# A change to a kernel

A Trainium2 kernel in Tile. Each change is traced through the code before it is run; then its result is given, and at the end why.

## The inputs

From the reference program:

~~~python
D_MODEL = 1024
BATCH = 1
SEQ = 256
DEPTH = 2
N_META = 16
HG_HEADS = 8
HG_DK = 128
HG_DV = D_MODEL // HG_HEADS
HG_DIM_K = HG_HEADS * HG_DK
HG_DIM_V = HG_HEADS * HG_DV
CHUNK = 16
PAD_FRONT = (-N_META) % CHUNK
CONV_DIM = D_MODEL
CONV_WIDTH = 31
D_FF = 2816
N_EXPERTS = 8
TOP_K = 2
D_FF_EXPERT = 3584
N_DENSE = (DEPTH + 1) // 2
N_MOE = DEPTH // 2
DN_ALPHA = (2 * DEPTH) ** 0.25
DN_BETA = (8 * DEPTH) ** -0.25
LN_EPS = 1e-5
RMS_EPS = 1e-6
OFF_Q = 0
OFF_F = OFF_Q + HG_DIM_K
OFF_I = OFF_F + HG_DIM_K
OFF_OG = OFF_I + HG_DIM_V
OFF_CV = OFF_OG + HG_DIM_V
OFF_CG = OFF_CV + CONV_DIM
OFF_GA = OFF_CG + CONV_DIM
OFF_GB = OFF_GA + D_MODEL
IN_COLS = OFF_GB + D_MODEL
kernel_name = "hgrn2_conformer_gated_moe_deepnorm"
~~~

The reference program's inputs, by name, type and shape:

~~~text
x: float32 [1, 256, 1024]
meta_tokens: float32 [16, 1024]
ln_in_g: float32 [1024]
ln_in_b: float32 [1024]
w_in: float32 [2, 1024, 8192]
lower_bounds: float32 [2, 1024]
hg_norm_g: float32 [2, 1024]
w_hg_out: float32 [2, 1024, 1024]
conv_w: float32 [2, 31, 1024]
conv_b: float32 [2, 1024]
conv_ln_g: float32 [2, 1024]
conv_ln_b: float32 [2, 1024]
w_conv_out: float32 [2, 1024, 1024]
w_out: float32 [2, 1024, 1024]
ln1_g: float32 [2, 1024]
ln1_b: float32 [2, 1024]
ffn_w_gate: float32 [1, 1024, 2816]
ffn_w_up: float32 [1, 1024, 2816]
ffn_w_down: float32 [1, 2816, 1024]
moe_router: float32 [1, 1024, 8]
moe_w_gate: float32 [1, 8, 1024, 3584]
moe_w_up: float32 [1, 8, 1024, 3584]
moe_w_down: float32 [1, 8, 3584, 1024]
ln2_g: float32 [2, 1024]
ln2_b: float32 [2, 1024]
~~~

## The kernel

This version passes the check below. Parts that the changes do not touch are left out, as marked.

~~~python
from contextlib import ExitStack
import concourse.bass as bass
import concourse.tile as tile
from concourse import mybir
from concourse.masks import make_identity
F32 = mybir.dt.float32
F32R = mybir.dt.float32r
I32 = mybir.dt.int32
U8 = mybir.dt.uint8
AF = mybir.ActivationFunctionType
ALU = mybir.AluOpType
AX = mybir.AxisListType
PSUM = bass.MemoryType.PSUM
P = 128
D = 1024
KB = D // P
NM = 16
S = 256
T = NM + S
# ... lines 20 to 23 left out
NE = 8
FFE = 3584
# ... lines 26 to 29 left out
CW = 256
CAP = 128
VECS = ["ln_in_g", "ln_in_b", "lower_bounds", "hg_norm_g", "conv_b", "conv_ln_g", "conv_ln_b",
        "ln1_g", "ln1_b", "ln2_g", "ln2_b"]
def f32(ap):
    return ap.bitcast(F32)
# ... lines 36 to 58 left out
    def activation(self, out, in_, func, **k):
        need = self.SETS.get(func)
        if need and need != self.now:
            self.eng.preload_act_table_set(need)
            self.now = need
        return self.eng.activation(out, in_, func, **k)
class Trunk:
    def __init__(self, ctx, tc, I, out, dbg=None):
        self.ctx, self.tc, self.nc, self.I, self.out = ctx, tc, tc.nc, I, out
        self.dbg = dbg or {}
        pool = lambda name, bufs, **k: ctx.enter_context(tc.tile_pool(name=name, bufs=bufs, **k))
# ... lines 70 to 72 left out
        self.hs = pool("halves", 17)
        self.tp = pool("temps", 6)
        self.sp = pool("small", 2)
        self.dp = tc.tile_pool(name="mixer", bufs=1)
        self.mp = None
        self.ps = pool("psum", 3, space=PSUM)
# ... lines 79 to 81 left out
        self.stream, self.fill, self.pend = [], [], []
        self.t_pe = self.t_dve = 0.0
        self.V = Priced(self.nc.vector, self)
        self.A = Tables(self.nc.scalar)
    def name(self, s="t"):
        self.n += 1
        return f"{s}{self.n}"
    def half(self, n, dt=F32, nm="hs", k=4):
        return self.hs.tile([P, k, n], dt, tag="hs", name=self.name(nm))
    def wide(self, n):
        return self.hs.tile([P, 4, n], F32, tag="wide", name=self.name("wide"), bufs=2)
    def halves(self, n, dt=F32, nm="hs"):
        return Halves([self.half(n, dt, nm), self.half(n, dt, nm)])
    def tmp(self, shape, dt=F32):
        return self.tp.tile(shape, dt, tag="tmp", name=self.name("tmp"))
    def mm(self, shape=(P, 512)):
        return self.ps.tile(list(shape), F32, tag="mm", name=self.name("mm"))
    def ca(self, shape=(P, 512)):
        return self.pc.tile(list(shape), F32, tag="ca", name=self.name("ca"))
    def st(self, shape=(P, 512)):
        return self.pst.tile(list(shape), F32, tag="st", name=self.name("st"))
    def pump(self):
        if self.stream:
            try:
                next(self.stream[0])
            except StopIteration:
                self.stream.pop(0)
        self.t_dve = max(self.t_dve, self.t_pe - 6.0)
        while self.fill and self.t_dve < self.t_pe:
            try:
                next(self.fill[0])
            except StopIteration:
                self.fill.pop(0)
    def drain(self, fill=True):
        while self.stream:
            try:
                next(self.stream[0])
            except StopIteration:
                self.stream.pop(0)
        while fill and self.fill:
            try:
                next(self.fill[0])
            except StopIteration:
                self.fill.pop(0)
    def flush(self):
        pend, self.pend = self.pend, []
        for f in pend:
            f()
# ... lines 130 to 132 left out
    def dumph(self, name, hv, n, lo=None):
        if name in self.dbg:
            for i in range(2):
# ... lines 136 to 138 left out
                if lo is not None:
                    self.nc.vector.tensor_tensor(t, a, f32(lo.t[i]), op=ALU.add)
# ... lines 141 to 143 left out
    def split(self, hi, lo, src, eng=None):
        self.A.activation(hi, src, AF.Copy)
        (eng or self.V).tensor_tensor(lo, src, f32(hi), op=ALU.subtract)
    def plan(self):
        I = self.I
# ... lines 149 to 151 left out
        def layer(l):
            wi = I["w_in"][l]
            mat = {n: (wi, i * D) for i, n in enumerate(["Q", "F", "I", "OG", "CV", "CG", "GA", "GB"])}
            mat["CO"], mat["HO"], mat["WO"] = [(I[n][l], 0) for n in ("w_conv_out", "w_hg_out", "w_out")]
            for n, j in self.order:
                w, c = mat[n]
                u.append(cols(w, c + j * CW))
# ... lines 159 to 163 left out
        for j in range(FF // CW):
            u.append(cols(I["ffn_w_gate"][0], j * CW))
            u.append(cols(I["ffn_w_up"][0], j * CW))
        wd = I["ffn_w_down"][0]
        for c in range(4):
            for a, b in ((0, 8), (8, 16), (16, 22)):
                u.append(wd[a * P:b * P, c * CW:(c + 1) * CW].rearrange("(k p) n -> p k n", p=P))
# ... lines 171 to 175 left out
    def load_ahead(self, upto):
        while len(self.loaded) < min(upto, len(self.units)):
            src = self.units[len(self.loaded)]
            t = self.rawp.tile([P, 2048], F32, tag="raw", name=self.name("raw"))
            k, n = src.shape[1], src.shape[2]
            v = t[:, :k * n].rearrange("p (k n) -> p k n", k=k)
            self.nc.sync.dma_start(v, src)
            self.loaded.append((t, k, n))
    def prep(self, upto):
        while len(self.ready) < min(upto, len(self.units)):
# ... lines 186 to 193 left out
            self.ready.append([a[:, :m].rearrange("p (k n) -> p k n", k=k) for a in (hi, lo)])
# ... lines 195 to 202 left out
    def gemm(self, x, lo, n, evac, psums=None, start=True, stop=True, kmap=None, kouter=False):
# ... lines 204 to 207 left out
        ps = psums or [self.mm((P, n)) for _ in range(2)]
        its = [(i, c) for i in range(k) for c in range(2)] if kouter else [(i, c) for c in range(2) for i in range(k)]
        for j, (i, c) in enumerate(its):
            xh, xl = x[0].blk(kmap[i], lo, lo + n), x[1].blk(kmap[i], lo, lo + n)
            a = slice(c * P, (c + 1) * P)
            first, last = start and i == 0, stop and i == k - 1
            nc.tensor.matmul(ps[c], whi[:, i, a], xh, start=first, stop=False)
            nc.tensor.matmul(ps[c], whi[:, i, a], xl, start=False, stop=False)
            nc.tensor.matmul(ps[c], wlo[:, i, a], xh, start=False, stop=last)
            self.t_pe += 3 * n * 0.000427
            if j == k - 1:
                self.flush()
# ... lines 220 to 222 left out
        if evac:
            self.pend.append(lambda: evac(ps))
        return ps
    def consts(self):
        nc, cp, I = self.nc, self.cp, self.I
        self.ident = cp.tile([P, P], F32, name="ident")
        make_identity(nc, self.ident)
        self.ones = cp.tile([P, P], F32, name="ones")
        nc.vector.memset(self.ones, 1.0 / D)
# ... lines 232 to 236 left out
    def level_masks(self):
        nc, cp = self.nc, self.cp
        self.masks = {}
        for h in (0, 1, 2, 4, 8, 16, 32, 64):
            f = self.tmp([P, P])
            if h == 0:
                nc.vector.tensor_copy(f, self.ident)
# ... lines 244 to 255 left out
    def params(self):
        nc, cp, I = self.nc, self.cp, self.I
        rows = self.tmp([P, P])
# ... lines 259 to 273 left out
        pt = self.st()
        nc.tensor.transpose(pt[:, :P], rows, self.ident)
        self.cols = cp.tile([P, P], F32, name="cols")
        nc.vector.tensor_copy(self.cols, pt[:, :P])
        self.cw = []
        for l in range(2):
            a = I["conv_w"][l].rearrange("j (b p) -> (j b) p", p=P)
            t0, t1 = self.tmp([P, P]), self.tmp([P, P])
            nc.scalar.dma_start(t0, a[0:P])
            nc.scalar.dma_start(t1[:120], a[P:248])
            pt = self.st()
            nc.tensor.transpose(pt[:, 0:P], t0, self.ident)
            nc.tensor.transpose(pt[:, P:248], t1[:120], self.ident[:120, :120])
            c = cp.tile([P, TAPS, KB], F32, name=f"cw{l}")
            nc.vector.tensor_copy(c.rearrange("p j b -> p (j b)"), pt[:, :248])
            self.cw.append(c)
    def col(self, nm, b, l=0):
        i = self.colix[nm] + l * KB + b
        return self.cols[:, i:i + 1]
    def lower_bound(self):
# ... lines 294 to 303 left out
        v.tensor_tensor(s, e0, e1, op=ALU.add)
        v.reciprocal(s, s)
        v.tensor_tensor(p0, e0, s, op=ALU.mult)
        v.tensor_tensor(e1, e1, s, op=ALU.mult)
        v.tensor_tensor(lb, p0, e1, op=ALU.add)
# ... lines 309 to 311 left out
        v.tensor_tensor(z, lb, has, op=ALU.mult)
        v.tensor_scalar(m, has, -1.0, 1.0, op0=ALU.mult, op1=ALU.add)
        v.tensor_tensor(z, z, m, op=ALU.add)
        self.A.activation(z, z, AF.Ln)
        v.tensor_scalar(m, m, -1e30, None, op0=ALU.mult)
        v.tensor_tensor(c[:, 0, :], z, m, op=ALU.add)
        v.tensor_scalar(c[:, 1, :], lb, -1.0, 1.0, op0=ALU.mult, op1=ALU.add)
# ... lines 319 to 325 left out
    def tok_stats(self, t, k):
        nc = self.nc
        st = self.sp.tile([P, 2, 6], F32, tag="bst", name=self.name("bst"))
        for c in range(2):
            nc.vector.bn_stats(st[:k, c, :], t[:k, c * 512:(c + 1) * 512])
        mv = self.sp.tile([P, 2], F32, tag="bmv", name=self.name("bmv"))
        nc.vector.bn_aggr(mv[:k], st[:k].rearrange("p c s -> p (c s)"))
        return mv, self.rstd_col(mv, k)
    def load_tokens(self):
        nc, I = self.nc, self.I
        x, m = I["x"][0], I["meta_tokens"]
        self.xt = []
        for i, (a, k) in enumerate(((0, 128), (128, 128), (256, 16))):
            t = self.hs.tile([P, D], F32, tag="hs", name=self.name("xt"))
# ... lines 340 to 344 left out
            self.xt.append((t, a, k))
    def input_norm(self):
        nc = self.nc
        for t, a, k in self.xt:
            mv, r = self.tok_stats(t, k)
            nc.vector.tensor_scalar(t[:k], t[:k], mv[:k, 0:1], r[:k], op0=ALU.subtract, op1=ALU.mult)
        hi, lo = self.halves(T, F32R, "h_hi"), self.halves(T, F32R, "h_lo")
        for b in range(KB):
            pt = self.mm((P, T))
            for t, a, k in self.xt:
                nc.tensor.transpose(pt[:, a:a + k], t[:k, b * P:(b + 1) * P], self.ident[:k, :k])
            f = self.tmp([P, T])
            nc.vector.tensor_scalar(f, pt, self.col("ln_in_g", b), self.col("ln_in_b", b),
                                    op0=ALU.mult, op1=ALU.add)
            self.split(hi.blk(b), lo.blk(b), f)
        return hi, lo
    def norm_sums(self, s, r, first, eng=None):
        nc = self.nc
        s1, s2 = s
        if first:
            self.A.activation(s1, r, AF.Copy)
            self.A.activation(s2, r, AF.Square)
        else:
            q = self.tmp(list(r.shape))
            self.A.activation(q, r, AF.Square)
            eng = eng or self.V
            eng.tensor_tensor(s1, s1, r, op=ALU.add)
            eng.tensor_tensor(s2, s2, q, op=ALU.add)
    def new_sums(self, n):
        t = self.tp.tile([P, 2, n], F32, tag="sums", name=self.name("sums"), bufs=1)
        return t[:, 0, :], t[:, 1, :]
    def norm_stats(self, s, n):
        nc = self.nc
        mu, e2 = self.st((P, n)), self.st((P, n))
        nc.tensor.matmul(mu, self.ones, s[0], start=True, stop=True)
        nc.tensor.matmul(e2, self.ones, s[1], start=True, stop=True)
        v = self.tmp([P, n])
# ... lines 382 to 384 left out
        rs = self.tp.tile([P, n], F32, tag="rstd", name=self.name("rstd"), bufs=1)
        self.A.activation(v, v, AF.Ln, bias=self.eps[:, 0:1])
        self.A.activation(rs, v, AF.Exp, scale=-0.5)
        return mu, rs
    def normed(self, r, mu, rs):
        t = self.tmp(list(r.shape))
        self.V.tensor_tensor(t, r, mu, op=ALU.subtract)
        self.V.tensor_tensor(t, t, rs, op=ALU.mult)
        return t
    def post_norm(self, r, s, g, b):
# ... lines 395 to 397 left out
        for i in range(KB):
            t = self.normed(r.blk(i), mu, rs)
            f = self.tmp([P, T])
# ... lines 401 to 403 left out
    def residual(self, r, h, ps, i, s):
        t = self.tmp([P, T])
        self.V.scalar_tensor_tensor(t, f32(h[1].blk(i)), ALPHA, ps, op0=ALU.mult, op1=ALU.add)
        self.V.scalar_tensor_tensor(r.blk(i), f32(h[0].blk(i)), ALPHA, t, op0=ALU.mult, op1=ALU.add)
        self.norm_sums(s, r.blk(i), i == 0)
    def conv(self, l, u, ready, s, t0, n, out):
        nc = self.nc
        cw = self.cw[l]
        for j in range(4):
# ... lines 413 to 415 left out
            acc = [self.st((P, n)) for _ in range(2)]
            for tap in range(TAPS):
                for c in range(2):
                    b = 2 * j + c
                    src = u.blk(b, t0 + tap, t0 + tap + n)
                    w = cw[:, tap, b:b + 1]
                    if tap == 0:
                        self.V.tensor_scalar(acc[c], src, w, self.col("conv_b", b, l), op0=ALU.mult, op1=ALU.add)
                    else:
                        self.V.scalar_tensor_tensor(acc[c], src, w, acc[c], op0=ALU.mult, op1=ALU.add)
                yield
            for c in range(2):
                b = 2 * j + c
                y = u.blk(b, 0, n)
                self.A.activation(y, acc[c], AF.Copy)
# ... lines 431 to 435 left out
        for b in range(KB):
            t = self.normed(u.blk(b, 0, n), mu, rs)
            f = self.tmp([P, n])
# ... lines 439 to 441 left out
    def forget(self, l, ps, j, c, k):
        nc, V = self.nc, self.V
        e = self.tmp([P, 2, T])
        z = self.tmp([P, 2, T])
        for i in range(2):
            self.A.activation(e[:, i, :], ps[i], AF.Abs)
        self.A.activation(e, e, AF.Exp, scale=-1.0)
        self.A.activation(e, e, AF.Ln, bias=1.0)
        b0 = 2 * j % 4
        cc, kk = c[:, b0:b0 + 2, :], k[:, b0:b0 + 2, :]
        w = None
        if l == 1:
            w = self.tmp([P, 2, T])
# ... lines 455 to 459 left out
        self.A.activation(kk, z, AF.Exp)
        if l == 0:
            return
        e = self.tmp([P, 2, T])
        self.A.activation(e, w, AF.Abs)
        self.A.activation(e, e, AF.Exp, scale=-1.0)
        self.A.activation(e, e, AF.Ln, bias=1.0)
        for i in range(2):
            b = 2 * j + i
            V.tensor_scalar(kk[:, i, :], kk[:, i, :], self.omlb[:, b:b + 1], None, op0=ALU.mult)
        V.scalar_tensor_tensor(w, w, 0.0, e, op0=ALU.max, op1=ALU.add)
        V.tensor_tensor(cc, cc, w, op=ALU.add)
    def values(self, ps, j):
        nc = self.nc
        for i in range(2):
            self.A.activation(self.itmp[i][:, :T], ps[i], AF.Copy)
        def turn():
            for i in range(2):
                pt = self.ca()
                for a in range(3):
                    nc.tensor.transpose(pt[:, a * P:(a + 1) * P], self.itmp[i][:, a * P:(a + 1) * P], self.ident)
                self.A.activation(self.v[:, :, 2 * j + i, :], pt[:, :384].rearrange("p (a v) -> p a v", a=3), AF.Copy)
        self.pend.append(turn)
    def attention(self, hf, c, k, q):
# ... lines 484 to 486 left out
        kq = [self.half(T, nm="kq") for _ in range(2)]
        banks = {}
        def mm_level(lev, ks, qs, tail):
            b = banks[lev] = []
            for blk in range(2):
                p = self.ca((P, 4, P))
# ... lines 493 to 495 left out
                b.append(p)
            self.t_pe += 1.8
            if tail:
                p = self.ca((P, 4, NM))
                for i in range(4):
                    nc.tensor.matmul(p[:NM, i, :], ks[:, i, S:T], qs[:, i, S:T], start=True, stop=True)
                b.append(p)
                self.t_pe += 0.35
        def keep(lev, h):
            b = banks.pop(lev)
            m = self.masks[h]
            for p, dst in zip(b, (a0[:, :, 0:P], a1[:, :, 0:P])):
                V.copy_predicated(dst, m[:, None, :].to_broadcast([P, 4, P]), p)
            if len(b) == 3:
                V.copy_predicated(a2, m[:NM, None, :NM].to_broadcast([NM, 4, NM]), b[2][:NM])
        def level(lev, h):
# ... lines 512 to 519 left out
            (cl, cr), (kl, _), (_, qr), (tl, tr) = parts(c), parts(k), parts(q), parts(t)
            last = (cl[:, :, h - 1:h] if h <= 8 else cl[:, :, :, h - 1:h]).to_broadcast(list(cl.shape))
            def one():
                if h > 1:
                    V.tensor_tensor(tl, last, cl, op=ALU.subtract)
# ... lines 525 to 527 left out
                else:
                    self.A.activation(tl, kl, AF.Copy)
            def two():
                V.tensor_tensor(cr, cr, last, op=ALU.add)
                V.tensor_tensor(tr, tr, qr, op=ALU.mult)
                if h > 1:
                    V.tensor_tensor(tl, tl, kl, op=ALU.mult)
            return one, two, lambda: mm_level(lev, t, t, h <= 8), lambda: keep(lev, h)
        def join_128(lev):
            t = kq[lev % 2]
            last = c[:, :, P - 1:P].to_broadcast([P, 4, P])
            def one():
                V.tensor_tensor(t[:, :, :P], last, c[:, :, :P], op=ALU.subtract)
                self.A.activation(t[:, :, P:T], c[:, :, P:T], AF.Exp)
                self.A.activation(t[:, :, :P], t[:, :, :P], AF.Exp)
            def two():
                V.tensor_tensor(c[:, :, P:S], c[:, :, P:S], last, op=ALU.add)
                V.tensor_tensor(t[:, :, P:T], t[:, :, P:T], q[:, :, P:T], op=ALU.mult)
                V.tensor_tensor(t[:, :, :P], t[:, :, :P], k[:, :, :P], op=ALU.mult)
            def three():
                p = self.ca((P, 4, P))
# ... lines 549 to 551 left out
                banks[lev] = p
            return one, two, three, lambda: self.A.activation(a0[:, :, P:2 * P], banks.pop(lev), AF.Copy)
        def join_256(lev):
            t, tq = kq[lev % 2], kq[1 - lev % 2]
            last = c[:, :, S - 1:S].to_broadcast([P, 4, S])
            def one():
                V.tensor_tensor(t[:, :, :S], last, c[:, :, :S], op=ALU.subtract)
                self.A.activation(t[:, :, :S], t[:, :, :S], AF.Exp)
            def two():
                V.tensor_tensor(t[:, :, :S], t[:, :, :S], k[:, :, :S], op=ALU.mult)
            def three():
                p = self.ca((P, 2, 4, NM))
# ... lines 564 to 568 left out
                banks[lev] = p
            def four():
                p = banks.pop(lev)
                V.tensor_copy(a0[:, :, S:T], p[:, 0])
                V.tensor_copy(a1[:, :, P:P + NM], p[:, 1])
            return one, two, three, four
        none = lambda: None
        steps = [(none, none, lambda: mm_level(-1, k, q, True), lambda: keep(-1, 0))]
        steps += [level(i, h) for i, h in enumerate((1, 2, 4, 8, 16, 32, 64))]
# ... lines 578 to 590 left out
    def heads(self, sog, o, t0, n):
        nc, V = self.nc, self.V
        prev = None
        for hd in range(NH + 1):
            if prev:
                ph, pp, sq = prev
                ms = self.ca((P, n))
                nc.tensor.matmul(ms, self.ones_h, sq, start=True, stop=True)
            cur = None
            if hd < NH:
                p = self.ca((P, T))
# ... lines 602 to 606 left out
            if prev:
                rs = self.tmp([P, n])
                self.A.activation(rs, ms, AF.Ln, bias=self.eps[:, 1:2])
                self.A.activation(rs, rs, AF.Exp, scale=-0.5)
                f = self.tmp([P, n])
                V.tensor_tensor(f, pp[:, t0:T], rs, op=ALU.mult)
                V.tensor_tensor(f, f, sog.blk(ph), op=ALU.mult)
                self.split(o[0].blk(ph), o[1].blk(ph), f)
            prev = None
            if cur:
                sq = self.tmp([P, n])
# ... lines 618 to 620 left out
    def mixer(self, l, h):
# ... lines 622 to 625 left out
        u = Halves([self.wide(T + PADL) for _ in range(2)])
# ... lines 627 to 629 left out
        self.fill.append(self.conv(l, u, ready, self.new_sums(n), t0, n, yc))
        c = Halves([None, None])
        k, q = Halves([None, None]), Halves([None, None])
        sg = {}
        def gate(ps, j):
            sg[j] = self.tmp([P, 2, T])
            for i in range(2):
                self.A.activation(sg[j][:, i, :], ps[i], AF.Sigmoid)
        def value(ps, j):
            for i in range(2):
                V.tensor_tensor(u.blk(2 * j + i, PADL, T + PADL), ps[i], sg[j][:, i, :], op=ALU.mult)
            ready.add(j)
        def copy_out(dst, fn=None):
            def f(ps, j):
                for i in range(2):
                    self.A.activation(dst.blk(2 * j + i), ps[i], AF.Copy)
# ... lines 646 to 653 left out
        def qfi(hf):
# ... lines 655 to 662 left out
            if hf == 0:
                self.flush()
                for nm, x in (("c", c), ("k", k), ("q", q)):
                    self.dumph(f"{nm}{l}", Halves([x.t[0], x.t[0]]), T)
            self.pend.append(lambda: self.stream.append(self.attention(hf, c.t[hf], k.t[hf], q.t[hf])))
# ... lines 668 to 673 left out
        def gained(hf):
            self.A.activation(sog.t[hf], sog.t[hf], AF.Silu)
            for b in range(4 * hf, 4 * hf + 4):
                self.A.activation(sog.blk(b), sog.blk(b), AF.Copy, scale=self.col("hg_norm_g", b, l))
# ... lines 678 to 685 left out
        while self.fill:
            try:
                next(self.fill[0])
            except StopIteration:
                self.fill.pop(0)
        self.dumph(f"yc{l}", yc[0], n, yc[1])
        o = self.halves(n, F32R, "o_hi"), self.halves(n, F32R, "o_lo")
        self.stream.append(self.heads(sog, o, t0, n))
        def conv_out(ps, j):
            for i in range(2):
                b = 2 * j + i
                V.tensor_tensor(m.blk(b), m.blk(b), ps[i], op=ALU.mult)
        for j in range(4):
            self.gemm(yc, 0, n, lambda ps, j=j: conv_out(ps, j))
        self.flush()
# ... lines 701 to 703 left out
        def merge(ps, j):
            for i in range(2):
                b = 2 * j + i
                f = self.tmp([P, n])
                V.tensor_tensor(f, ga.blk(b), ps[i], op=ALU.mult)
                V.tensor_tensor(f, f, m.blk(b), op=ALU.add)
# ... lines 710 to 712 left out
        self.flush()
        self.dumph(f"mx{l}", mx[0], n, mx[1])
        return mx
    def out_proj0(self, h, mx):
        r, s = Halves([self.wide(T) for _ in range(2)]), self.new_sums(T)
        def evac(ps, j):
            for i in range(2):
                self.residual(r, h, ps[i], 2 * j + i, s)
        for j in range(4):
            self.gemm(mx, 0, T, lambda ps, j=j: evac(ps, j), kouter=j == 0)
        self.flush()
        return self.post_norm(r, s, "ln1_g", "ln1_b")
    def ffn(self, h):
        nc, V = self.nc, self.V
        nb = FF // P
        gh = [self.half(T, F32R, "f_hi") for _ in range((nb + 3) // 4)]
        gl = [self.half(T, F32R, "f_lo") for _ in range((nb + 3) // 4)]
        hid = Halves(gh), Halves(gl)
        gs = {}
        def gate(ps, j):
            gs[j] = self.tmp([P, 2, T])
            for i in range(2):
                self.A.activation(gs[j][:, i, :], ps[i], AF.Silu)
        def up(ps, j):
            f = self.tmp([P, 2, T])
            for i in range(2):
                b = 2 * j + i
                V.tensor_tensor(f[:, i, :], gs[j][:, i, :], ps[i], op=ALU.mult)
                self.split(hid[0].blk(b), hid[1].blk(b), f[:, i, :])
        for j in range(FF // CW):
            self.gemm(h, 0, T, lambda ps, j=j: gate(ps, j), kouter=j == 0)
            self.gemm(h, 0, T, lambda ps, j=j: up(ps, j))
        self.flush()
        r, s = Halves([self.wide(T) for _ in range(2)]), self.new_sums(T)
        def evac(ps, c):
            for i in range(2):
                self.residual(r, h, ps[i], 2 * c + i, s)
        for c in range(4):
            ps = None
            for a, b in ((0, 8), (8, 16), (16, 22)):
                ps = self.gemm(hid, 0, T, (lambda ps, c=c: evac(ps, c)) if b == 22 else None, psums=ps,
                               start=a == 0, stop=b == 22, kmap=list(range(a, b)), kouter=c == 0)
        self.flush()
        return self.post_norm(r, s, "ln2_g", "ln2_b")
    def bcast_rows(self, *names):
# ... lines 758 to 764 stand in the diff
        nc = self.nc
        mv, rs = self.tok_stats(r, P)
        nc.vector.tensor_scalar(r, r, mv[:, 0:1], rs, op0=ALU.subtract, op1=ALU.mult)
        nc.vector.tensor_tensor(r, r, self.gb[g], op=ALU.mult)
        nc.vector.tensor_tensor(r, r, self.gb[b], op=ALU.add)
    def residual_tok(self, h):
        nc = self.nc
        res = [self.hs.tile([P, D], F32, tag="wide", name=self.name("res"), bufs=2) for _ in range(2)]
        for b in range(KB):
            f = self.tmp([P, S])
            nc.vector.tensor_tensor(f, f32(h[0].blk(b, NM, T)), f32(h[1].blk(b, NM, T)), op=ALU.add)
            pt = self.ca()
            for tt in range(2):
                nc.tensor.transpose(pt[:, tt * P:(tt + 1) * P], f[:, tt * P:(tt + 1) * P], self.ident)
            for tt in range(2):
                self.A.activation(res[tt][:, b * P:(b + 1) * P], pt[:, tt * P:(tt + 1) * P], AF.Copy, scale=ALPHA)
        return res
    def out_proj1(self, mx, res):
        nc = self.nc
        def evac(ps, j):
            for tt in range(2):
                v = res[tt][:, j * CW:(j + 1) * CW]
                nc.vector.tensor_tensor(v, ps[tt], v, op=ALU.add)
        for j in range(4):
            whi, wlo = self.unit()
            ps = []
            for tt in range(2):
                p = self.mm((P, CW))
                for k in range(KB):
                    a = mx[0].blk(k, tt * P, (tt + 1) * P), mx[1].blk(k, tt * P, (tt + 1) * P)
                    nc.tensor.matmul(p, a[0], whi[:, k, :], start=k == 0, stop=False)
                    nc.tensor.matmul(p, a[0], wlo[:, k, :], start=False, stop=False)
                    nc.tensor.matmul(p, a[1], whi[:, k, :], start=False, stop=k == KB - 1)
                ps.append(p)
            self.flush()
            self.prep(self.used + 2)
            self.pend.append(lambda ps=ps, j=j: evac(ps, j))
        self.flush()
        for tt in range(2):
            self.tok_norm(res[tt], "ln1_g", "ln1_b")
        return res
    def moe_consts(self):
        nc, cp, I = self.nc, self.cp, self.I
        self.iota = cp.tile([P, 2 * P], F32, name="iota")
        nc.gpsimd.iota(self.iota, pattern=[[1, 2 * P]], base=0, channel_multiplier=0, allow_small_or_imprecise_dtypes=True)
        self.before = cp.tile([P, P], F32, name="before")
# ... lines 811 to 815 left out
        self.tie = cp.tile([P, NE, NE], F32, name="tie")
        nc.gpsimd.memset(self.tie, 1.0)
        nc.gpsimd.affine_select(out=self.tie, in_=self.tie, compare_op=ALU.is_ge, fill=0.0, base=-1,
                                pattern=[[1, NE], [-1, NE]], channel_multiplier=0)
        self.rt = cp.tile([P, KB, NE], F32, name="rt")
        nc.gpsimd.dma_start(self.rt, I["moe_router"][0].rearrange("(k p) e -> p k e", p=P))
    def rank(self, out, x):
        v = self.nc.vector
        gt = self.tmp([P, NE, NE])
        eq = self.tmp([P, NE, NE])
        xj = x[:, None, :].to_broadcast([P, NE, NE])
        xe = x[:, :, None].to_broadcast([P, NE, NE])
        v.tensor_tensor(eq, xj, xe, op=ALU.is_equal)
        v.tensor_tensor(gt, xj, xe, op=ALU.is_gt)
        v.tensor_tensor(eq, eq, self.tie, op=ALU.mult)
        v.tensor_tensor(gt, gt, eq, op=ALU.add)
        v.tensor_reduce(out, gt, axis=AX.X, op=ALU.add)
    def route(self, ht):
        nc, cp = self.nc, self.cp
        v = nc.vector
        lp = self.st((P, 2, NE))
        for tt in range(2):
            for g in range(2):
                pt = self.ca((P, 4, P))
                for i in range(4):
                    k = 4 * g + i
                    nc.tensor.transpose(pt[:, i, :], ht[tt][:, k * P:(k + 1) * P], self.ident)
                hT = self.tmp([P, 4, P])
                if g:
                    self.A.activation(hT, pt, AF.Copy)
                else:
                    v.tensor_copy(hT, pt)
                for i in range(4):
                    nc.tensor.matmul(lp[:, tt, :], hT[:, i, :], self.rt[:, 4 * g + i, :],
                                     start=g + i == 0, stop=g == 1 and i == 3)
        small = lambda nm, sh: cp.tile(sh, F32, name=nm)
        lg, rk, sel = small("lg", [P, 2, NE]), small("rk", [P, 2, NE]), small("sel", [P, 2, NE])
        v.tensor_copy(lg, lp)
        for tt in range(2):
            self.rank(rk[:, tt], lg[:, tt])
        v.tensor_scalar(sel, rk, 1.5, None, op0=ALU.is_lt)
        pp = self.st((P, 3, NE))
# ... lines 858 to 862 left out
        cnt, er = small("cnt", [P, NE]), small("er", [P, NE])
        v.tensor_copy(cnt, pp[:, 2, :])
        self.rank(er, cnt)
        at = small("at", [P, NE, NE])
        v.tensor_tensor(at, er[:, None, :].to_broadcast([P, NE, NE]),
                        self.iota[:, :NE, None].to_broadcast([P, NE, NE]), op=ALU.is_equal)
        def sorted_by_count(out, x):
            t = self.tmp([P, NE, NE])
            v.tensor_tensor(t, at, x[:, None, :].to_broadcast([P, NE, NE]), op=ALU.mult)
            v.tensor_reduce(out, t, axis=AX.X, op=ALU.add)
        ei, n = small("ei", [P, 2, NE]), cp.tile([P, 2, NE], I32, name="ein")
        sorted_by_count(ei[:, 0], self.iota[:, :NE])
        v.tensor_copy(n[:, 0], ei[:, 0])
        self.expert = [nc.values_load(n[0:1, 0, p:p + 1], engines=[mybir.EngineType.SP], min_val=0, max_val=NE - 1)
                       for p in range(NE)]
        key, self.key = small("key", [P, 2, NE]), small("keyp", [P, 2, NE])
        v.scalar_tensor_tensor(key, pp[:, 0:2, :], 1.0, sel, op0=ALU.add, op1=ALU.mult)
        v.tensor_scalar(key, key, -1.0, None, op0=ALU.add)
        for tt in range(2):
            sorted_by_count(self.key[:, tt], key[:, tt])
        self.prep_moe = lambda: self.gates(lg, sel, sorted_by_count)
        sorted_by_count(ei[:, 1], cnt)
        v.tensor_copy(n[:, 1], ei[:, 1])
        self.count = n[:, 1]
    def gates(self, lg, sel, sorted_by_count):
        nc, v = self.nc, self.nc.vector
        small = lambda nm, sh: self.cp.tile(sh, F32, name=nm)
        mx, ex, sm = small("mx", [P, 2]), small("ex", [P, 2, NE]), small("sm", [P, 2])
        v.tensor_reduce(mx, lg, axis=AX.X, op=ALU.max)
        v.tensor_tensor(ex, lg, mx[:, :, None].to_broadcast([P, 2, NE]), op=ALU.subtract)
        self.A.activation(ex, ex, AF.Exp)
        v.tensor_tensor(ex, ex, sel, op=ALU.mult)
        v.tensor_reduce(sm, ex, axis=AX.X, op=ALU.add)
        v.reciprocal(sm, sm)
        v.tensor_tensor(ex, ex, sm[:, :, None].to_broadcast([P, 2, NE]), op=ALU.mult)
        self.gate = small("gatep", [P, 2, NE])
        for tt in range(2):
            sorted_by_count(self.gate[:, tt], ex[:, tt])
    def moe_units(self, seq):
        I = self.I
        G = FFE // 512
        u = []
        for kind, p, g in seq:
            e = bass.ds(self.expert[p], 1)
            for h in range(2):
                if kind == "d":
                    r = (4 * g + 2 * h) * P
                    src = I["moe_w_down"][0, e, r:r + 2 * P, :]
                else:
                    src = I["moe_w_gate" if kind == "g" else "moe_w_up"][0, e, 4 * h * P:(4 * h + 4) * P, g * 512:(g + 1) * 512]
# ... lines 913 to 926 stand in the diff
            for i, p in enumerate(ps):
                self.nc.vector.tensor_scalar(oh[:, tt, i, :], self.iota[:, :width], key[:, tt, p:p + 1], None,
                                             op0=ALU.is_equal)
        return oh
# ... lines 931 to 963 stand in the diff
                f()
        else:
            self.tasks += todo
# ... lines 967 to 976 stand in the diff
        if kind != "d":
            x = self.x[p][0]
            banks = [self.mm((P, 512)) for _ in range(2 if wide else 1)]
        if kind == "d":
            fh, fl = self.hid.pop((p, g))
        for h in range(2):
            whi, wlo = self.unit()
            if kind == "d":
                for j, y in enumerate(self.y[p]):
                    for i in range(2):
                        b = 2 * h + i
# ... lines 988 to 994 stand in the diff
            else:
                for j in range(4 if wide else 1):
                    for i in range(4):
                        a, b = x[0](4 * h + i), x[1](4 * h + i)
                        first, last = h == 0 and i == 0, h == 1 and i == 3
                        if wide:
                            dst = banks[j // 2][:, (j % 2) * CW:(j % 2 + 1) * CW]
                            w = slice(j * P, (j + 1) * P)
                            first = first and j % 2 == 0
                            nc.tensor.matmul(dst, whi[:, i, w], a, start=first, stop=False, skip_group_check=True)
                            nc.tensor.matmul(dst, whi[:, i, w], b, start=False, stop=False, skip_group_check=True)
                            nc.tensor.matmul(dst, wlo[:, i, w], a, start=False, stop=last, skip_group_check=True)
                        else:
                            nc.tensor.matmul(banks[0], a, whi[:, i, :], start=first, stop=False)
                            nc.tensor.matmul(banks[0], a, wlo[:, i, :], start=False, stop=False)
                            nc.tensor.matmul(banks[0], b, whi[:, i, :], start=False, stop=last)
            if h == 0:
                self.flush()
            self.prep(self.used + 2)
        if kind == "g":
# ... lines 1015 to 1035 stand in the diff
                self.hid[p, g] = fh, fl
# ... lines 1037 to 1043 stand in the diff
                pt = self.ca((P, 4, P))
                for i in range(4):
                    nc.tensor.transpose(pt[:, i, :], f[:, i * P:(i + 1) * P], self.ident)
                def split():
                    self.split(fh, fl, pt)
                    self.hid[p, g] = fh, fl
                self.pend.append(split)
            self.pend2.append(turn)
    def finish(self, p):
        nc = self.nc
        ys = self.y.pop(p)
        _, box, i = self.x[p]
        oh = box["oh"]
        width = oh.shape[3]
        parts = []
        for y in ys:
            yh, yl = self.four(F32R), self.four(F32R)
            for c in range(2):
                w = slice(c * 512, (c + 1) * 512)
                self.split(yh[:, w], yl[:, w], y[c])
            parts.append((yh, yl))
        m = len(ys)
        ot = self.tmp([P, m, 2, P], F32R)
        def turn():
            pt = self.ca((P, m, 2, P))
            for j in range(m):
                for tt in range(2):
                    nc.tensor.transpose(pt[:, j, tt, :], f32(oh[:, tt, i, j * P:(j + 1) * P]), self.ident)
            self.pend.append(lambda: self.A.activation(ot, pt, AF.Copy))
        def back(tt, c):
            def f():
                w = slice(c * 512, (c + 1) * 512)
                z = self.ca((P, 512))
                k = 0
                for j in range(m):
                    for part in parts[j]:
                        nc.tensor.matmul(z, ot[:, j, tt, :], part[:, w], start=k == 0, stop=k == 2 * m - 1)
                        k += 1
                a = self.acc[tt][:, w]
                self.pend.append(lambda: nc.vector.scalar_tensor_tensor(a, z, self.gate[:, tt, p:p + 1], a,
                                                                        op0=ALU.mult, op1=ALU.add))
            return f
        self.tasks = [turn] + [back(tt, c) for tt in range(2) for c in range(2)] + self.tasks
    def second(self):
# ... lines 1088 to 1101 stand in the diff
            if self.tasks:
# ... lines 1103 to 1112 stand in the diff
            for tt in range(2):
                self.split(hh[tt], hl[tt], ht[tt])
            self.parts = hh, hl
            self.wide = {0}
            self.gather([0], self.key, 2 * CAP, now=True)
            self.prep_moe()
# ... lines 1119 to 1126 stand in the diff
        self.wide = set()
        def rest(p):
            self.gather([p], key2, CAP, now=True)
            seq = self.moe_seq([p])
            self.units += self.moe_units(seq)
            self.moe_run(seq, {})
        n1 = nc.values_load(self.count[0:1, 1:2], min_val=0, max_val=S)
        with self.tc.If(n1 > CAP):
            rest(1)
            n2 = nc.values_load(self.count[0:1, 2:3], min_val=0, max_val=S)
            with self.tc.If(n2 > CAP):
                rest(2)
        for tt in range(2):
            self.tok_norm(ht[tt], "ln2_g", "ln2_b")
            nc.sync.dma_start(self.out[0, tt * P:(tt + 1) * P, :], ht[tt])
    def run(self):
        nc, cp = self.nc, self.cp
        self.plan()
        self.load_tokens()
        self.load_ahead(3)
        self.consts()
        self.params()
        h = self.input_norm()
        self.dumph("h0", h[0], T, h[1])
        self.lower_bound()
        self.level_masks()
        dp = self.dp.__enter__()
        self.v = dp.tile([P, 3, NH, P], F32, name="v")
        self.att0 = dp.tile([P, NH, T], F32, name="att0")
        self.att1 = dp.tile([P, NH, P + NM], F32, name="att1")
        self.att2 = dp.tile([NM, NH, NM], F32, name="att2")
        for t in (self.att0, self.att1, self.att2):
            nc.gpsimd.memset(t, 0.0)
        self.itmp = [dp.tile([P, 384], F32, name=f"itmp{i}") for i in range(2)]
        for t in self.itmp:
            nc.gpsimd.memset(t[:, T:], 0.0)
        self.moe_consts()
        with self.tc.manual_schedule():
# ... lines 1165 to 1172 left out
        self.mp = self.ctx.enter_context(self.tc.tile_pool(name="moe", bufs=2))
        with self.tc.manual_schedule():
            self.bcast_rows("ln1_g", "ln1_b")
            ht = self.out_proj1(mx, self.residual_tok(h))
        for tt in range(2):
            self.dump(f"h3_{tt}", ht[tt])
        self.moe(ht)
def trunk(tc, I, out, dbg=None):
# ... lines 1181 to 1185 left out
def kernel(**inputs):
# ... lines 1187 to 1191 left out
    for name in _INS:
        a = np.ascontiguousarray(inputs[name])
        arrays[f"in_{name}_dram"] = a
        aps[name] = nc.dram_tensor(f"in_{name}_dram", a.shape, mybir.dt.from_np(a.dtype), kind="ExternalInput").ap()
    out = nc.dram_tensor("out_0_dram", (1, S, D), F32, kind="ExternalOutput").ap()
# ... lines 1197 to 1200 left out
~~~

## The check

Each version is built for the chip and then run in the instruction-level simulator with its race detector on. The run must end, and the outputs must be finite and agree with the reference within bounds. A version can fail by a data race, a semaphore race, a deadlock, NaN or inf, wrong values, a read of memory that it has not written, or a refusal by the build. The simulator fills memory that was never written with NaN and refuses most reads of bytes that still belong to an earlier tile. Tile gives a tile its slot at its first write; tiles of one tag take their slots in the order in which the code first writes them, while other ready work may be reordered; a deadlock over slots is found when the kernel is built.

## Change 1, to the kernel above

~~~diff
--- before.py
+++ after.py
@@ -758,7 +758,7 @@
         nc = self.nc
         self.gb = {}
         for nm in names:
-            t = self.mp.tile([P, D], F32, tag="gb", name=self.name("gb"))
+            t = self.four(F32)
             nc.gpsimd.dma_start(t, self.I[nm][1:2, :].to_broadcast([P, D]))
             self.gb[nm] = t
     def tok_norm(self, r, g, b):
@@ -913,14 +913,24 @@
                 u.append(src.rearrange("e (k p) n -> p (e k) n", p=P))
         return u
     @staticmethod
-    def moe_seq(positions):
+    def moe_seq(positions, wide=False):
         G = FFE // 512
-        seq, last = [], None
-        for p in positions:
+        seq = [("g", 0, 0), ("u", 0, 0)] if wide else []
+        held = [("d", 0, 0)] if wide else []
+        for n, p in enumerate(positions):
+            more = wide and n + 1 < G
             for g in range(G):
-                seq += [("g", p, g), ("u", p, g)] + ([("d", *last)] if last else [])
-                last = p, g
-        return seq + [("d", *last)]
+                seq += [("g", p, g)] + held + [("u", p, g)]
+                held = []
+                if g:
+                    seq.append(("d", p, g - 1))
+                if more and g == 2:
+                    seq.append(("g", 0, n + 1))
+            if more:
+                seq.append(("u", 0, n + 1))
+                held = [("d", 0, n + 1)]
+            seq.append(("d", p, G - 1))
+        return seq
     def one_hot(self, ps, key, width):
         oh = self.mp.tile([P, 2, len(ps), width], F32R, tag="oh", name=self.name("oh"), bufs=2)
         for tt in range(2):
@@ -931,33 +941,37 @@
     def gather(self, ps, key, width, now=False):
         nc = self.nc
         n = len(ps) * width
-        xs, box = [[None, None], [None, None]], {}
+        per = 2 * P * 4 // width // 2
+        xs, box = {}, {}
         def tiles():
             box["oh"] = self.one_hot(ps, key, width)
-            for part in range(2):
-                for j in range(2):
-                    xs[part][j] = self.hs.tile([P, 4, n], F32R, tag="hs", name=self.name("xg"))
+            for p in ps:
+                for part in range(2):
+                    for j in range(KB // per):
+                        xs[p, part, j] = self.hs.tile([P, per, width], F32R, tag="hs", name=self.name("xg"))
         def slice_(kk, part):
             def f():
                 if kk + part == 0:
                     tiles()
                 src, oh = self.parts[part], box["oh"]
-                pt = self.ca((P, 2, n))
+                pt = self.ca((P, 2, len(ps), width))
                 for i in range(2):
                     k = 2 * kk + i
                     for tt in range(2):
-                        nc.tensor.matmul(pt[:, i, :], src[tt][:, k * P:(k + 1) * P], oh[:, tt], start=tt == 0, stop=tt == 1)
-                dst = xs[part][kk // 2][:, 2 * (kk % 2):2 * (kk % 2) + 2, :]
-                if part:
-                    self.pend.append(lambda: self.A.activation(dst, pt, AF.Copy))
-                else:
-                    self.pend.append(lambda: nc.vector.tensor_copy(dst, pt))
+                        nc.tensor.matmul(pt[:, i], src[tt][:, k * P:(k + 1) * P], oh[:, tt], start=tt == 0, stop=tt == 1)
+                def evac():
+                    for i, p in enumerate(ps):
+                        dst = xs[p, part, 2 * kk // per][:, 2 * kk % per:2 * kk % per + 2, :]
+                        if part:
+                            self.A.activation(dst, pt[:, :, i], AF.Copy)
+                        else:
+                            nc.vector.tensor_copy(dst, pt[:, :, i])
+                self.pend.append(evac)
                 if now:
                     self.flush()
             return f
         for i, p in enumerate(ps):
-            self.x[p] = [[lambda k, part=part, i=i: xs[part][k // 4][:, k % 4, i * width:(i + 1) * width]
-                          for part in range(2)], box, i]
+            self.x[p] = [[lambda k, part=part, p=p: xs[p, part, k // per][:, k % per, :] for part in range(2)], box, i]
         todo = [slice_(kk, part) for kk in range(4) for part in range(2)]
         if now:
             for f in todo:
@@ -967,10 +981,10 @@
     def moe_item(self, kind, p, g, wide):
         nc = self.nc
         G = FFE // 512
-        if kind == "d" and g == 0:
+        if kind == "d" and wide:
+            self.y[p] = [[self.ca((P, 512)) for _ in range(2)], [self.st((P, 512)) for _ in range(2)]]
+        elif kind == "d" and g == 0:
             self.y[p] = [[self.st((P, 512)) for _ in range(2)]]
-            if wide:
-                self.y[p].append([self.ca((P, 512)) for _ in range(2)])
         while kind == "d" and (p, g) not in self.hid:
             self.flush()
             self.second()
@@ -988,7 +1002,7 @@
                         w = slice(j * P, (j + 1) * P)
                         for c in range(2):
                             cc = slice(c * 512, (c + 1) * 512)
-                            first, last = g == 0 and b == 0, g == G - 1 and b == 3
+                            first, last = b == 0 and (wide or g == 0), b == 3 and (wide or g == G - 1)
                             nc.tensor.matmul(y[c], fh[:, b, w], whi[:, i, cc], start=first, stop=False)
                             nc.tensor.matmul(y[c], fh[:, b, w], wlo[:, i, cc], start=False, stop=False)
                             nc.tensor.matmul(y[c], fl[:, b, w], whi[:, i, cc], start=False, stop=last)
@@ -1015,21 +1029,36 @@
             self.pend.append(lambda: self.silu(p, g, banks))
         elif kind == "u":
             self.pend.append(lambda: self.times(p, g, banks, wide))
+        elif wide:
+            self.pend.append(lambda: self.gain(p, g, self.y[p]))
         elif g == G - 1:
             self.pend.append(lambda: self.finish(p))
+    def gain(self, p, g, ys):
+        if g == 0:
+            self.sum = [self.four(F32) for _ in ys]
+        for s, y in zip(self.sum, ys):
+            for c in range(2):
+                w = s[:, c * 512:(c + 1) * 512]
+                if g == 0:
+                    self.A.activation(w, y[c], AF.Copy)
+                else:
+                    self.nc.vector.tensor_tensor(w, w, y[c], op=ALU.add)
+        if g == FFE // 512 - 1:
+            self.y[p] = [[s[:, c * 512:(c + 1) * 512] for c in range(2)] for s in self.sum]
+            self.finish(p)
     def silu(self, p, g, banks):
         t = self.four(F32) if len(banks) == 2 else self.tmp([P, 512])
         for i, b in enumerate(banks):
             self.A.activation(t[:, i * 512:(i + 1) * 512], b, AF.Silu)
-        self.sg = t
+        self.sg[p] = t
     def four(self, dt):
-        return self.mp.tile([P, D], dt, tag="four", name=self.name("four"), bufs=4)
+        return self.mp.tile([P, D], dt, tag="four", name=self.name("four"), bufs=6)
     def times(self, p, g, banks, wide):
         nc = self.nc
         if wide:
             f = self.four(F32)
             for i, b in enumerate(banks):
-                nc.vector.tensor_tensor(f[:, i * 512:(i + 1) * 512], self.sg[:, i * 512:(i + 1) * 512], b, op=ALU.mult)
+                nc.vector.tensor_tensor(f[:, i * 512:(i + 1) * 512], self.sg[p][:, i * 512:(i + 1) * 512], b, op=ALU.mult)
             fh, fl = [self.hs.tile([P, 4, CW], F32R, tag="hs", name=self.name("fw")) for _ in range(2)]
             def split():
                 self.split(fh, fl, f.rearrange("p (b n) -> p b n", b=4))
@@ -1037,7 +1066,7 @@
             self.pend2.append(split)
         else:
             f = self.tmp([P, 512])
-            nc.vector.tensor_tensor(f, self.sg, banks[0], op=ALU.mult)
+            nc.vector.tensor_tensor(f, self.sg[p], banks[0], op=ALU.mult)
             fs = self.hs.tile([P, 2, 4, P], F32R, tag="hs", name=self.name("fs"))
             fh, fl = fs[:, 0], fs[:, 1]
             def turn():
@@ -1088,14 +1117,17 @@
         late, self.pend2 = self.pend2, []
         for f in late:
             f()
-    def moe_run(self, seq, start):
-        for kind, p, g in seq:
+    def moe_run(self, seq, start, ahead=0):
+        for n, (kind, p, g) in enumerate(seq):
             if kind == "g" and g == 0 and p in start:
                 start[p]()
             self.moe_item(kind, p, g, p in self.wide)
             self.second()
-            if self.tasks:
-                self.tasks.pop(0)()
+            for _ in range(4 if n < ahead else 1):
+                if self.tasks:
+                    self.tasks.pop(0)()
+                    if n < ahead:
+                        self.flush()
         while self.pend or self.pend2 or self.tasks:
             self.flush()
             self.second()
@@ -1103,10 +1135,10 @@
                 self.tasks.pop(0)()
     def moe(self, ht):
         nc = self.nc
-        self.x, self.y, self.hid, self.tasks, self.pend2, self.acc = {}, {}, {}, [], [], ht
+        self.x, self.y, self.hid, self.sg, self.tasks, self.pend2, self.acc = {}, {}, {}, {}, [], [], ht
         with self.tc.manual_schedule():
             self.route(ht)
-            seq = self.moe_seq(range(NE))
+            seq = self.moe_seq(range(1, NE), True)
             self.units += self.moe_units(seq)
             self.load_ahead(self.used + 3)
             hh, hl = [[self.hs.tile([P, D], F32R, tag="hs", name=self.name("hp")) for _ in range(2)] for _ in range(2)]
@@ -1119,8 +1151,9 @@
             self.prep(self.used + 2)
             for tt in range(2):
                 nc.gpsimd.tensor_scalar(ht[tt], ht[tt], ALPHA, None, op0=ALU.mult)
-            pairs = {0: [1, 2], 2: [3, 4], 4: [5, 6], 6: [7]}
-            self.moe_run(seq, {p: (lambda q=q: self.gather(q, self.key, CAP)) for p, q in pairs.items()})
+            self.gather([1, 2], self.key, CAP)
+            pairs = {2: [3, 4], 4: [5, 6], 6: [7]}
+            self.moe_run(seq, {p: (lambda q=q: self.gather(q, self.key, CAP)) for p, q in pairs.items()}, 2)
             self.bcast_rows("ln2_g", "ln2_b")
         key2 = self.cp.tile([P, 2, NE], F32, name="key2")
         nc.vector.tensor_scalar(key2, self.key, -float(CAP), None, op0=ALU.add)
~~~

### Trace

1. The hunks, in order.
 - `bcast_rows`: gain and bias rows move from tag "gb" to tag "four", each [P, 1024] F32 (4096 B).
 - `moe_seq`: position 0 is interleaved with positions 1..7. Its "d" items are delayed through `held`.
 - `gather`: one tile per (p, part, j) under tag "hs", with `per = 2 * P * 4 // width // 2`. The PSUM tile becomes (P, 2, len(ps), width), with evacuation per position.
 - `moe_item`: the wide "d" takes two "ca" and two "st" banks per g, and start/stop falls per item.
 - `gain` (new): sums wide outputs in SBUF tiles of tag "four". `self.sg` becomes a dict, and "four" goes from 4 to 6 slots.
 - `moe_run`: `ahead` pops four tasks and flushes after each.
 - `moe`: `self.sg` is created, the sequence is `range(1, NE), True`, `gather([1, 2])` is queued before the run, and later pairs start at 2, 4 and 6.

2. Space for the first hunk. "gb" took two tiles in a pool of `bufs=2`, which is 8192 B. "four" grows by two slots, also 8192 B. The sums cancel, so no space refusal comes from here. The rows for ln1 are last read by `tok_norm` in `out_proj1`, before the MoE begins.

3. Order of the sequence, by hand, with G = 7. It opens `g00 u00`. For n=0, p=1: `g10 d00 u10`, `g11 u11 d10`, `g12 u12 d11 g01`, ..., `g16 u16 d15`, `u01`, `d16`. For p=2, `g20 d01 u20` follows. `more` holds for n=0..5, so position 0's groups 1..6 are spread through p=1..6. The last are `g06` and `u06` inside p=6, and `d06` follows `g70`. Every (0, g) appears once per kind. For `rest`, `held` is empty and the sequence is the plain one. The units come from the same `seq`, so weights match items.

4. Is `self.sg[p]` clobbered by the interleaving? `g01` is followed by p=1 items before `u01`. The dict keys 0 and 1 are separate, and `moe` makes the dict before use. That closes.

5. Wide accumulation. With `wide`, `first` is b == 0 and `last` is b == 3, where b = 2*h + i over h, i in 0..1. Each of the four banks starts once and stops once per g. `gain` copies at g == 0 and adds afterwards, reading one PSUM operand and one SBUF operand on VectorE, which the Trainium skill's PSUM page permits. At g == 6 it replaces `self.y[p]` and calls `finish`. The arithmetic is complete. Bank counts of "ca" and "st" are set in lines left out.

6. Gather shapes. For width 256: 2*128*4 = 1024, //256 = 4, //2 = 2, so `per` = 2 and KB // per = 4. Each tile is [P, 2, 256], 2048 B. For width 128: 1024//128 = 8, //2 = 4, so `per` = 4 and two tiles per part, each [P, 4, 128], also 2048 B. Indices: kk=3 with per 2 gives tile 3, blocks 0:2. kk=3 with per 4 gives tile 1, blocks 2:4. The reader uses k // per and k % per, which agree. The PSUM tile is 2*256*4 = 2048 B, one bank. Values are right.

7. How many "hs" slots does this take? `self.hs = pool("halves", 17)` gives 17 slots, and none of these tiles overrides `bufs`. A slot serves one tile however small the tile is. The wide gather now makes 2 parts * 4 = 8 tiles, where the old code made 4. A pair makes 2 positions * 2 parts * 2 = 8, where the old code made 4.

8. Live tiles when the run begins. `hh, hl` are four "hs" tiles, read by every gather up to `[7]`. `gather([0], ..., now=True)` adds 8, for 12. Those 8 are read by every `g0x` and `u0x` up to `u06` in p=6. Five slots remain.

9. First trips of `moe_run`, `ahead` = 2. Items 0 and 1 (`g00`, `u00`) each pop four tasks, so all eight slices of [1, 2] are issued there. First writes of the pair: kk=0 part 0 writes tiles (1,0,0) and (2,0,0), reaching 14; kk=0 part 1 writes (1,1,0) and (2,1,0), reaching 16. kk=1 reuses them. kk=2 part 0 writes (1,0,1), the 17th, and then (2,0,1), the 18th. (2,1,1) would be the 20th. The two `fw` tiles of `u00` compete as well and only make it tighter.

10. Can a slot come free before the 18th first write? `hh`/`hl` wait for gathers [3,4], [5,6] and [7], whose tiles are first written later. The x0 tiles wait for `g01..u06`, and the `fw` tiles of (0,1) onward take their "hs" slots after the pair's. Tiles (1,·,0) and (2,·,0) are read in p=1 and p=2 up to g=6. `g10` sums over k = 0..7, so it needs (1,1,1), whose first write stands behind (2,0,1) in tag order. Even if the `fw` pair of (0,0) got in first and were freed by `d00`, that would return only the two slots it took. No other holder can retire, so the waits form a cycle.

11. Could other ready work break it? Reordering does not help, because tag order fixes who gets the next slot and each release depends on a tile further back. The earlier "hs" tiles (`h`, `mx`) are past their last reads, and freeing them is already assumed in the count of 12.

12. A second place: "oh" keeps `bufs=2`. The tile for position 0 is read by `finish(0)`, now near p=7. The tile for [1, 2] is read by `finish(2)`. `gather([3, 4])` begins at `g20` and writes a third one on VectorE, ahead of p=2's own `times` on that FIFO queue. That is also a wait without release if code order is kept, but step 10 is met earlier.

13. Ranking. The "hs" demand of 20 tiles against 17 slots, with none releasable, is certain and comes first; the "oh" shortage follows. Values, indices and SBUF space showed no fault. The forecast is a deadlock over slots, expected to be found when the kernel is built.

Verdict before the run: it deadlocks (chance of passing: 4 in 100).

### Result

The version deadlocked.

~~~text
DeadlockException: Deadlock detected!
Tile xg1221_10310 (needed by I-10466, InstTensorCopy from kernel.py::968) is waiting for a slot of tag 'hs' of pool 'halves' (bufs=17); all of that tag's slots are held by hp1178_10092, hp1179_10093, hp1180_10094, hp1181_10095, xg1183_10103, xg1184_10104, xg1185_10105, xg1186_10106, xg1187_10107, xg1188_10108, xg1189_10109, xg1190_10110, xg1216_10305, xg1217_10306, xg1218_10307, xg1220_10309, xg1222_10311.
Tile ca1243_10481 (needed by I-10482, InstMatmult from kernel.py::961) is waiting for a slot of tag 'ca' of pool 'psumc' (bufs=3); all of that tag's slots are held by ca1237_10455, ca1241_10467, ca1242_10474.
Tile raw1245_10501 (needed by I-10502, InstDMACopy from kernel.py::182) is waiting for a slot of tag 'raw' of pool 'raw' (bufs=3); all of that tag's slots are held by raw1212_10294, raw1231_10395, raw1234_10449.
If the tiles on a line above must be live at the same time, raise bufs= for their tag or give some of them another tag.
  line 1230, in kernel: with tile.TileContext(nc) as tc:
~~~

## Trying a fix

Steps 7 to 10 hold. hp1178–1181, xg1183–1190 and xg1216, 1217, 1218, 1220, 1222 fill 17 slots; xg1221 is the 18th. The last `// 2` in `per` halves the tiles; it must go. Step 12 needs a third "oh" slot; `finish(0)` would overfill "four".

~~~diff
--- before.py
+++ after.py
@@ -933,5 +933,5 @@
         return seq
     def one_hot(self, ps, key, width):
-        oh = self.mp.tile([P, 2, len(ps), width], F32R, tag="oh", name=self.name("oh"), bufs=2)
+        oh = self.mp.tile([P, 2, len(ps), width], F32R, tag="oh", name=self.name("oh"), bufs=3)
         for tt in range(2):
             for i, p in enumerate(ps):
@@ -942,5 +942,5 @@
         nc = self.nc
         n = len(ps) * width
-        per = 2 * P * 4 // width // 2
+        per = 2 * P * 4 // width
         xs, box = {}, {}
         def tiles():
@@ -1053,5 +1053,5 @@
         self.sg[p] = t
     def four(self, dt):
-        return self.mp.tile([P, D], dt, tag="four", name=self.name("four"), bufs=6)
+        return self.mp.tile([P, D], dt, tag="four", name=self.name("four"), bufs=5)
     def times(self, p, g, banks, wide):
         nc = self.nc
@@ -1087,5 +1087,6 @@
         parts = []
         for y in ys:
-            yh, yl = self.four(F32R), self.four(F32R)
+            yh, yl = [self.hs.tile([P, D], F32R, tag="hs", name=self.name("yw")) if p in self.wide else self.four(F32R)
+                      for _ in range(2)]
             for c in range(2):
                 w = slice(c * 512, (c + 1) * 512)
~~~

Gathers now take four "hs" slots each; the count peaks at 17. "oh" gets 2048 B more. At `finish(0)`, two sums, two parts of `finish(6)` and four new parts would exceed six "four" slots, so its parts use "hs", where `hh`, `hl` and x0 are dead. Then "four" peaks at four; five slots give back 4096 B, so space shrinks. The left-out counts of "st" banks remain the main risk, along with weight staging. Chance of passing: 80 in 100.

The patched version deadlocked.

~~~text
DeadlockException: Deadlock detected!
Tile four2895_19660 (needed by I-18750, BassTileConditionalBlock from kernel.py::1168) is waiting for a slot of tag 'four' of pool 'moe' (bufs=5); only 2 of that tag's slots are held (by four2712_18729, four2713_18731), but this control-flow block can't start until as many are free as its body uses.
If the tiles on a line above must be live at the same time, raise bufs= for their tag or give some of them another tag.
  line 1231, in kernel: with tile.TileContext(nc) as tc:
~~~

### A second try, on top of the first

The first fault is gone: no "hs" or "oh" tile waits any more. The first try fell short by cutting "four" to 5. The message concerns tag 'four': four2712_18729 and four2713_18731 hold 2 slots, so 3 are free, and the conditional block needs more. The two held tiles are the rows of `bcast_rows("ln2_g", "ln2_b")`, still needed by the last `tok_norm`. In the block, `rest(1)` and the nested `rest(2)` each call `finish`, which takes `yh` and `yl` from "four": 2 + 2 = 4. Change 1 put the rows under this tag, and `bufs=5` left one slot too few. Another tag for these parts would do. After `moe_run` no "hs" tile is needed, so taking the parts from "hs" costs no space.

~~~diff
--- before.py
+++ after.py
@@ -1087,5 +1087,6 @@
         parts = []
         for y in ys:
-            yh, yl = [self.hs.tile([P, D], F32R, tag="hs", name=self.name("yw")) if p in self.wide else self.four(F32R)
+            yh, yl = [self.four(F32R) if self.wide and p not in self.wide else
+                      self.hs.tile([P, D], F32R, tag="hs", name=self.name("yw"))
                       for _ in range(2)]
             for c in range(2):
~~~

With `self.wide` empty, `rest` takes its parts from "hs", so the conditional block uses no "four" slot and the two rows may stay. Inside, "hs" holds two gathered tiles, a few `fs` tiles and two parts at a time, far below 17, with nothing held from outside. During the main run nothing changes, and space stays the same. A fault in the values, or one that appears only after scheduling ends, could still show, since no build has yet got that far. Chance of passing: 82 in 100.

The patched version passed the check.

The run confirms that tiles of `D // width` blocks, written `2 * P * 4 // width`, and the slot changes together build and give right values; it was not run on a chip. The patch cures the fault and keeps the interleaving. The first forecast's "Then "four" peaks at four" leaves out what the conditional block must find free before it starts: two held rows and the block's four make six. Two of its statements fail: the gather of `[7]` and those in `rest` take two "hs" tiles each, not four, and no printed count leads to the peak of 17. Both tries also treat `hh` and `hl` as dead too early. `rest` calls `gather`, which reads `self.parts`, so "`hh`, `hl` and x0 are dead" is true of x0 only. "After `moe_run` no "hs" tile is needed" and "nothing held from outside" are false: these four tiles stay held for the conditional block. The run shows that the block still fits. No run tested the "oh" slot or the `finish(0)` move alone, so neither is shown to be needed.

## Why change 1 failed

The rule is Tile's slot rule: a slot serves one tile, however small, until that tile's last use. Before the change each gather took four tiles, so the four `hp` tiles and two gathers made 12.

The second run adds a rule: a conditional block whose tiles of a tag are all new and no more than `bufs`, like the four of "four" here, starts only when that many slots of the tag are free. By the count above, change 1's six slots of "four" would have met it; no run of change 1 reached the block.

On a chip. The build stops while the instructions are being ordered, so no program exists and nothing reaches a chip.

The trace in hindsight. The forecast was right, and steps 7 to 10 decided it.

Step 9 is false in "The two `fw` tiles of `u00` compete as well": `split` runs from `pend2` at the next item, after all eight slices of the pair, and no `fw` is among the holders.

Step 12 is false in "ahead of p=2's own `times`": `finish(1)` puts five tasks in front, so `one_hot` for [3, 4] comes at `d20`, after `times` of groups 0 and 1. It still precedes groups 2 to 6, so the "oh" wait holds by the code. No run showed it, and the patched version gives "oh" a third slot.

Step 8 names the readers of `hh` and `hl` only up to `[7]`; the gathers in `rest` read them too, which makes their lives longer and leaves the forecast as it is.

Step 11's assumption about earlier "hs" tiles is settled by the holders.

To carry over. When a change splits an operand into smaller tiles of one tag or lengthens their lives, count tiles live together, not bytes, against `bufs`, and ask which holder can retire before the next first write. Before cutting a tag's `bufs`, count what a later conditional block uses as well.
